# A change to a kernel

A Trainium2 kernel in Tile for eight cores. Each change is traced through the code before it is run; then its result is given, and at the end why.

## The inputs

From the reference program:

~~~python
D_MODEL = 2048
BATCH = 1
SEQ = 256
DEPTH = 2
RET_HEAD_DIM = 256
RET_HEADS = (D_MODEL // 2) // RET_HEAD_DIM
RET_WIDTH = RET_HEADS * RET_HEAD_DIM
RET_CHUNK = 128
POOL_WINDOWS = (2, 4, 8, 16)
POOL_WIDTH = D_MODEL - RET_WIDTH
POOL_GROUP = POOL_WIDTH // len(POOL_WINDOWS)
EVEN_IN = 4 * RET_WIDTH + POOL_WIDTH
ATTN_HEAD_DIM = 64
ATTN_Q_HEADS = D_MODEL // ATTN_HEAD_DIM
ATTN_KV_HEADS = ATTN_Q_HEADS // 8
ATTN_GROUP = ATTN_Q_HEADS // ATTN_KV_HEADS
ATTN_Q_WIDTH = ATTN_Q_HEADS * ATTN_HEAD_DIM
ATTN_KV_WIDTH = ATTN_KV_HEADS * ATTN_HEAD_DIM
ODD_IN = ATTN_Q_WIDTH + 2 * ATTN_KV_WIDTH
WINDOW = 128
ATTN_BLOCK = 128
D_FF = 5632
CONV_WIDTH = 3
N_EVEN = (DEPTH + 1) // 2
N_ODD = DEPTH // 2
DEEPNORM_ALPHA = (2 * DEPTH) ** 0.25
DEEPNORM_BETA = (8 * DEPTH) ** -0.25
LN_EPS = 1e-5
kernel_name = 'hybrid_retention_pool_swa_sink_convffn'
_drawn_inputs = setup_float32
def setup_float32(seed: int = 0) -> dict:
    key = jax.random.key(0)
    ks = jax.random.split(key, 16)
    def nrm(k, shape, scale):
        return jax.random.normal(k, shape, jnp.float32) * scale
    return {
        'x': nrm(ks[0], (BATCH, SEQ, D_MODEL), 1.0),
        'ln_gain': 1.0 + nrm(ks[1], (DEPTH, 2, D_MODEL), 0.02),
        'ln_bias': nrm(ks[2], (DEPTH, 2, D_MODEL), 0.02),
        'even_w_in': nrm(ks[3], (N_EVEN, D_MODEL, EVEN_IN), D_MODEL ** -0.5),
        'pool_w': nrm(ks[4], (N_EVEN, len(POOL_WINDOWS), POOL_GROUP, POOL_GROUP), POOL_GROUP ** -0.5),
        'pool_scale': 1.0 + nrm(ks[5], (N_EVEN, POOL_WIDTH), 0.1),
        'even_w_out': nrm(ks[6], (N_EVEN, D_MODEL, D_MODEL), DEEPNORM_BETA * D_MODEL ** -0.5),
        'attn_w_qkv': nrm(ks[7], (N_ODD, D_MODEL, ODD_IN), D_MODEL ** -0.5),
        'attn_b_qkv': nrm(ks[8], (N_ODD, ODD_IN), 0.02),
        'attn_sinks': nrm(ks[9], (N_ODD, ATTN_Q_HEADS), 0.5),
        'attn_w_out': nrm(ks[10], (N_ODD, ATTN_Q_WIDTH, D_MODEL), DEEPNORM_BETA * ATTN_Q_WIDTH ** -0.5),
        'ffn_w_in': nrm(ks[11], (DEPTH, D_MODEL, 2 * D_FF), D_MODEL ** -0.5),
        'ffn_conv_w': nrm(ks[12], (DEPTH, CONV_WIDTH, 2 * D_FF), CONV_WIDTH ** -0.5),
        'ffn_conv_b': nrm(ks[13], (DEPTH, 2 * D_FF), 0.02),
        'ffn_w_out': nrm(ks[14], (DEPTH, D_FF, D_MODEL), DEEPNORM_BETA * D_FF ** -0.5),
    }
def setup_float32(seed=0):
    import zlib
    import numpy as np
    out = dict(_drawn_inputs(seed))
    spreads = {}
    factors = {'attn_b_qkv': 8.0, 'attn_sinks': 5.103, 'ffn_conv_b': 6.075}
    for name, (base, spread) in spreads.items():
        noise = np.random.default_rng([zlib.crc32(name.encode()), seed]).standard_normal(out[name].shape)
        drawn = base * np.exp(spread * noise) if base else spread * noise
        out[name] = jnp.asarray(drawn.astype(out[name].dtype))
    for name, factor in factors.items():
        out[name] = (out[name] * factor).astype(out[name].dtype)
    return out
def setup_inputs():
    return {k: jnp.asarray(v).astype(jnp.bfloat16) for k, v in setup_float32(0).items()}
~~~

## The kernel

This version passes the check below.

~~~python
import math
import numpy as np
import ml_dtypes
import concourse.bass as bass
from concourse import mybir
from concourse.libnrt import (
    TRN2_NUM_CORES_PER_NODE,
    PhysicalAddress,
    get_dma_mask_from_physical,
    logical_to_physical_core_id,
)
from concourse.kernels.custom_comms.operand import DstId, remote_transfer
BF = mybir.dt.bfloat16
F32 = mybir.dt.float32
ALU = mybir.AluOpType
AF = mybir.ActivationFunctionType
AX = mybir.AxisListType
D = 2048
S = 256
KB = D // 128
ALPHA = float((2 * 2) ** 0.25)
EPS = 1e-5
FF = 5632
FC = FF // 8
NCH = 2
N = S // NCH
NG = N + 2
IN_FLIGHT = 1100 * 1024
ALLC = ("core_a", "core_b", "hbm")
PAIR = ("core_a", "core_b")
def input_shard_spec():
    return {
        "even_w_in": (None, "hbm", None),
        "pool_w": (None, PAIR, None, "hbm"),
        "pool_scale": (None, ALLC),
        "attn_sinks": (None, ALLC),
        "attn_w_out": (None, ALLC, None),
        "ffn_w_out": (None, ALLC, None),
    }
def _tables():
    j = np.arange(128)[:, None].astype(np.float64)
    i = np.arange(128)[None, :].astype(np.float64)
    dec = np.zeros((4, 128, 256))
    pool = np.zeros((4, 128, 384))
    for h in range(4):
        lg = math.log1p(-(2.0 ** (-5.0 - h)))
        sc = 256.0 ** -0.5
        dec[h, :, :128] = np.where(i >= j, np.exp(lg * np.maximum(i - j, 0)), 0.0) * sc
        dec[h, :, 128:] = np.exp(lg * (128 + i - j)) * sc
        w = (2, 4, 8, 16)[h]
        t = np.arange(256)[None, :]
        s = np.arange(256)[:, None]
        p = ((s <= t) & (s > t - w)) / np.minimum(t + 1, w) - (s == t)
        pool[h, :, :256] = p[:128]
        pool[h, :, 256:] = p[128:, 128:]
    slopes = (2.0 ** (-8.0 / 32)) ** np.arange(1, 33)
    slo = np.broadcast_to(slopes.reshape(8, 1, 4), (8, 128, 4)).astype(np.float32)
    hi = slo.astype(ml_dtypes.bfloat16).astype(np.float32)
    slo = np.concatenate([hi, slo - hi], axis=2)
    qi = np.arange(128)[:, None]
    kj = np.arange(256)[None, :]
    delta = 128 + qi - kj
    nd = np.where((delta >= 0) & (delta < 128), -delta, -1e30)
    return (
        dec.astype(np.float32),
        pool.astype(ml_dtypes.bfloat16),
        np.ascontiguousarray(slo).astype(np.float32),
        nd.astype(ml_dtypes.bfloat16),
        np.eye(128).astype(ml_dtypes.bfloat16),
    )
def _pair_plan():
    plans = []
    for slot in (0, 1):
        phys = [logical_to_physical_core_id(lg, slot, trn_type="TRN2") for lg in range(TRN2_NUM_CORES_PER_NODE)]
        to = {}
        for lg, ps in enumerate(phys):
            pd = phys[lg ^ 1]
            to[ps] = (pd, get_dma_mask_from_physical(ps, pd))
        plans.append(to)
    return plans
def kernel(tc, ins, outs):
    nc = tc.nc
    out = outs[0]
    G = [list(range(8))]
    dec_np, pool_np, slo_np, nd_np, id_np = _tables()
    dec_d = nc.inline_tensor(dec_np, name="dec_t")
    pool_d = nc.inline_tensor(pool_np, name="pool_t")
    slo_d = nc.inline_tensor(slo_np, name="slo_t")
    nd_d = nc.inline_tensor(nd_np, name="nd_t")
    id_d = nc.inline_tensor(id_np, name="id_t")
    blk_np = np.kron(np.eye(16), np.full((8, 8), 1.0 / 8)).astype(np.float32)
    blk_d = nc.inline_tensor(blk_np, name="blk_t")
    ET = mybir.EngineType
    with (
        tc.sbuf_pool(name="const", bufs=1) as cp,
        tc.sbuf_pool(name="win", bufs=4) as wip,
        tc.sbuf_pool(name="win1", bufs=2) as wip1,
        tc.sbuf_pool(name="win2", bufs=2) as wip2,
        tc.sbuf_pool(name="wout", bufs=8) as wop,
        tc.sbuf_pool(name="act", bufs=1) as ap_,
        tc.sbuf_pool(name="tmp", bufs=2) as tp,
        tc.sbuf_pool(name="tmp1", bufs=1) as tp1,
        tc.sbuf_pool(name="tmp3", bufs=3) as tp3,
        tc.psum_pool(name="ps", bufs=5) as pp,
        tc.psum_pool(name="ps2", bufs=2) as pp2,
        tc.psum_pool(name="ps3", bufs=1) as pp3,
    ):
        flight = []
        def wait_for(d, name, reason):
            tc.add_manual_dep(d.ins, name,
                              mybir.DependencyInfo(mybir.DependencyClass.Sync, mybir.DependencyReason.DATA), reason=reason)
        def ld(out, in_, limit=IN_FLIGHT):
            d = nc.sync.dma_start(out=out, in_=in_)
            size = 2 * math.prod(out.shape)
            left = limit - size
            for prev, n in reversed(flight):
                if left < n:
                    wait_for(d, prev, "few loads in flight")
                    break
                left -= n
            flight.append((d.ins.name, size))
            return d
        queue = []
        def later(out, in_):
            queue.append((out, in_))
        def pump(size=None, after=None, limit=IN_FLIGHT):
            while queue and (size is None or size > 0):
                o, i = queue.pop(0)
                d = ld(o, i, limit)
                if after is not None:
                    wait_for(d, after.ins.name, "behind an exchange")
                    after = None
                if size is not None:
                    size -= 2 * math.prod(o.shape)
        ident = cp.tile([128, 128], BF, name="ident")
        ld(out=ident[:], in_=id_d[:, :])
        pid = nc.sync.partition_id()
        pair = pid // 2
        half = pid % 2
        krows = lambda a: a.rearrange("(k p) c -> p k c", p=128)
        xin_t = wop.tile([128, D], BF, name="wout")
        xin = [xin_t[:, c * 1024:(c + 1) * 1024] for c in range(NCH)]
        for c in range(NCH):
            ld(out=xin[c], in_=ins["x"][0, c * N:(c + 1) * N, bass.ds(half * 1024, 1024)])
        ewin = ins["even_w_in"]
        win0 = []
        for g, ks in enumerate(((0, 2, 4), (4, 8))):
            t = wip1.tile([128, 8192], BF, name="win1") if g == 0 else wip2.tile([128, 7168], BF, name="win2")
            tv = t[:, 0:5120].rearrange("p (k c) -> p k c", k=4)
            for k, e in zip(ks, ks[1:]):
                rows = slice(k * 128, e * 128)
                for b in range(5):
                    ld(out=tv[:, k - 4 * g:e - 4 * g, b * 256:(b + 1) * 256],
                       in_=krows(ewin[0, rows, bass.ds(b * 1024 + pair * 256, 256)]))
            win0 += [tv[:, k, :] for k in range(4)]
        dec = cp.tile([128, 256], F32, name="dec")
        ld(out=dec[:], in_=dec_d[bass.ds(pair, 1), :, :].rearrange("o p f -> (o p) f"))
        pmat = cp.tile([128, 384], BF, name="pmat")
        ld(out=pmat[:], in_=pool_d[bass.ds(pair, 1), :, :].rearrange("o p f -> (o p) f"))
        pw = cp.tile([128, 2, 128], BF, name="pw")
        ld(out=pw[:], in_=krows(ins["pool_w"][0, 0, :, :]))
        psc_b = cp.tile([128, 1], BF, name="psc_b")
        ld(out=psc_b[:], in_=ins["pool_scale"][0, :].rearrange("(p b) -> p b", b=1))
        ewo = ins["even_w_out"]
        wout0 = []
        for k in range(2):
            t = wop.tile([128, D], BF, name="wout")
            later(out=t[:], in_=ewo[0, bass.ds(k * 1024 + pid * 128, 128), :])
            wout0.append(t[:])
        snd_t = ap_.tile([128, NCH, 8, 2 * N], BF, name="snd")
        snd = [snd_t[:, c] for c in range(NCH)]
        PW = 1280
        snd_f = snd_t[:].rearrange("p c r f -> p (c r f)")
        psnd = snd_f[:, 0:2 * PW].rearrange("p (c f) -> p c f", c=2)
        xo_in = snd_f[:, 2 * PW:2 * PW + NCH * 256].rearrange("p (c f) -> p c f", c=NCH)
        later(out=xo_in, in_=ins["x"][0, :, bass.ds(pid * 256, 256)].rearrange("(c p) f -> p c f", p=N))
        slo = cp.tile([128, 8], F32, name="slo")
        later(out=slo[:], in_=slo_d[bass.ds(pid, 1), :, :].rearrange("o p f -> (o p) f"))
        nd = cp.tile([128, 256], BF, name="nd")
        later(out=nd[:], in_=nd_d[:, :])
        lnr = tp1.tile([128, 4, 2 * N], BF, name="a1")[0:4, 0:2, :]
        for gi, nm in enumerate(("ln_gain", "ln_bias")):
            ld(out=lnr[:, gi, :], in_=ins[nm][:, :, bass.ds(pid * 256, 256)].rearrange("l s f -> (l s) f"))
        def load_conv(l):
            t = cp.tile([8, FC], BF, name=f"cwr{l}")
            for b in range(2):
                later(out=t[b * 4:b * 4 + 3, :], in_=ins["ffn_conv_w"][l, :, bass.ds(b * FF + pid * FC, FC)])
                later(out=t[b * 4 + 3:b * 4 + 4, :], in_=ins["ffn_conv_b"][l:l + 1, bass.ds(b * FF + pid * FC, FC)])
            return t
        def load_ffn_in(l):
            fw = ins["ffn_w_in"]
            cwr = load_conv(l)
            win = []
            for g, (c0, n, kk) in enumerate(((0, 256, 4), (256, 448, 2))):
                if g == 0:
                    ts = [wip.tile([128, 4096], BF, name="win") for b in range(2)]
                else:
                    ts = [wip1.tile([128, 8192], BF, name="win1"), wip2.tile([128, 7168], BF, name="win2")]
                tv = [t[:].rearrange("p (k c) -> p k c", k=KB) for t in ts]
                for b in range(2):
                    for k in range(0, KB, kk):
                        later(out=tv[b][:, k:k + kk, 0:n],
                              in_=krows(fw[l, k * 128:(k + kk) * 128, bass.ds(b * FF + pid * FC + c0, n)]))
                win.append(tv)
            return win, cwr
        def load_ffn_out(l):
            wo = []
            for k in range(6):
                n = 128 if k < 5 else 64
                t = wop.tile([128, D], BF, name="wout")
                for h in range(2):
                    later(out=t[0:n, h * 1024:(h + 1) * 1024],
                       in_=ins["ffn_w_out"][l, k * 128:k * 128 + n, h * 1024:(h + 1) * 1024])
                wo.append(t[:])
            return wo
        ffn0 = load_ffn_in(0)
        wo0 = load_ffn_out(0)
        n_ffn0 = len(queue)
        wq = cp.tile([128, KB, 384], BF, name="wq")
        qw = ins["attn_w_qkv"]
        for k in range(0, KB, 4):
            later(out=wq[:, k:k + 4, 0:256], in_=krows(qw[0, k * 128:(k + 4) * 128, bass.ds(pid * 256, 256)]))
            later(out=wq[:, k:k + 4, 256:320], in_=krows(qw[0, k * 128:(k + 4) * 128, bass.ds(2048 + pair * 64, 64)]))
            later(out=wq[:, k:k + 4, 320:384], in_=krows(qw[0, k * 128:(k + 4) * 128, bass.ds(2304 + pair * 64, 64)]))
        bq = cp.tile([128, 3], BF, name="bq")
        bqi = ins["attn_b_qkv"]
        later(out=bq[:, 0:2], in_=bqi[0, bass.ds(pid * 256, 256)].rearrange("(b p) -> p b", p=128))
        for hh in range(2):
            later(out=bq[hh * 64:hh * 64 + 64, 2:3],
               in_=bqi[0, bass.ds(2048 + hh * 256 + pair * 64, 64)].rearrange("(p i) -> p i", i=1))
        snk_b = cp.tile([128, 4], BF, name="snk_b")
        later(out=snk_b[:], in_=ins["attn_sinks"][0:1, :].broadcast_to((128, 4)))
        wao = []
        for k in range(2):
            t = wop.tile([128, D], BF, name="wout")
            later(out=t[:], in_=ins["attn_w_out"][0, k * 128:(k + 1) * 128, :])
            wao.append(t[:])
        sg = [ap_.tile([128, 256], BF, name=f"sg{c}") for c in range(NCH)]
        ones = cp.tile([128, 128], BF, name="ones")
        identf = cp.tile([128, 128], F32, name="identf")
        nhalf = cp.tile([128, 1], F32, name="nhalf")
        lng_b = cp.tile([128, 2, 4, 2], BF, name="lng_b")
        lng = cp.tile([128, 2, 4, 2], F32, name="lng")
        lnga = cp.tile([128, 2, 2], F32, name="lnga")
        psc = cp.tile([128, 1], F32, name="psc")
        nsnk = cp.tile([128, 4], F32, name="nsnk")
        diag = cp.tile([128, 8, 128], BF, name="diag")
        bqf = cp.tile([128, 3], F32, name="bqf")
        snk = cp.tile([128, 4], F32, name="snk")
        cwf = cp.tile([128, 4, 11], F32, name="cwf")
        dummy = cp.tile([128, 1], F32, name="dummy")
        rs = [ap_.tile([128, 8, 2 * N], BF, name=f"rs{c}") for c in range(NCH)]
        ag = [ap_.tile([128, 8, 2, NG], BF, name=f"ag{c}") for c in range(NCH)]
        zs = [ap_.tile([128, 2, NG], BF, name=f"zs{c}") for c in range(NCH)]
        RM = [ap_.tile([128, 2, N], F32, name=f"RM{c}") for c in range(NCH)]
        base = [ap_.tile([128, N], BF, name=f"base{c}") for c in range(NCH)]
        corr = ap_.tile([128, 12, N], BF, name="corr")
        halo = ap_.tile([128, 6, 2, 2], BF, name="halo")
        sr = [ap_.tile([128, 8, 2], F32, name=f"sr{c}") for c in range(NCH)]
        prcv = [ap_.tile([128, PW], BF, name=f"prcv{c}") for c in range(NCH)]
        xo = [ap_.tile([128, 2, N], BF, name=f"xo{c}") for c in range(NCH)]
        xt = [prcv[c][:, 0:256].rearrange("p (m f) -> p m f", m=8) for c in range(NCH)]
        Pt = [prcv[c][:, 256:1280].rearrange("p (h k) -> p h k", h=4) for c in range(NCH)]
        mm = nc.tensor.matmul
        pst = pp3.tile([128, 512], F32, name="pst")
        def warm(n):
            for _ in range(2 * n):
                mm(pst[:, 384:512], ones[:], ones[:], start=True, stop=True)
        def acc():
            return pp.tile([128, 512], F32, name="acc")
        def table(func):
            nc.scalar.activation(dummy[:], nhalf[:], func)
        with (
            tc.collective(
                replica_groups=G,
                shared_outs=[t[:] for t in rs] + [t[:] for t in ag] + [t[:] for t in sr] + [t[:] for t in prcv],
                sems=4 * NCH * 3 + NCH,
            ) as cc,
            tc.manual_schedule(engines={ET.PE, ET.DVE, ET.Activation, ET.Pool}),
        ):
            sems = list(cc.sems)
            nc.vector.memset(ones[:], 1.0)
            warm(18)
            nc.vector.memset(nhalf[:], -0.5)
            for c in range(NCH):
                nc.gpsimd.memset(base[c][:], 0.0)
            nc.gpsimd.memset(corr[:], 0.0)
            table(AF.Silu)
            nc.gpsimd.tensor_copy(identf[:], ident[:])
            def xk(c, kb):
                return ag[c][:, kb // 2, kb % 2, :]
            xT = [ag[c][:].rearrange("p r b n -> p (r b) n")[:, :, 0:N] for c in range(NCH)]
            for c in range(NCH):
                for g4 in range(2):
                    pt = pp2.tile([128, 4, N], BF, name="tr")
                    for q in range(4):
                        kb = g4 * 4 + q
                        nc.tensor.transpose(pt[:, q, :], xin[c][:, kb * 128:(kb + 1) * 128], ident[:])
                    eng = nc.vector.tensor_copy if g4 % 2 == 0 else nc.scalar.copy
                    eng(xT[c][:, g4 * 4:g4 * 4 + 4, :], pt[:])
                    warm(4)
            pt = pp2.tile([128, 4, N], BF, name="tr")
            for gi in range(2):
                for b in range(2):
                    nc.tensor.transpose(pt[:, gi * 2 + b, 0:4], lnr[:, gi, b * 128:(b + 1) * 128], ident[0:4, 0:4])
            nc.vector.tensor_copy(lng_b[:], pt[:, :, 0:4].rearrange("p (g b) l -> p g l b", g=2))
            nc.gpsimd.tensor_copy(lng[:], lng_b[:])
            nc.gpsimd.tensor_scalar(lnga[:], lng[:, :, 2, :], ALPHA, None, ALU.mult)
            pqk = [acc() for _ in range(NCH)]
            pvg = [acc() for _ in range(NCH)]
            pu = acc()
            for k in range(KB // 2):
                for c in range(NCH):
                    for m in range(4):
                        mm(pqk[c][:, m * N:(m + 1) * N], win0[k][:, m * 128:(m + 1) * 128], xT[c][:, k, :],
                           start=(k == 0 and m == 0), stop=(k == KB // 2 - 1), skip_group_check=True)
                    mm(pvg[c][:], xT[c][:, k, :], win0[k][:, 512:1024], start=(k == 0), stop=(k == KB // 2 - 1))
                    mm(pu[:, c * 256:(c + 1) * 256], xT[c][:, k, :], win0[k][:, 1024:1280],
                       start=(k == 0 and c == 0), stop=(k == KB // 2 - 1), skip_group_check=True)
            ffn1 = load_ffn_in(1)
            warm(24)
            pump(800 * 1024)
            hs, last = [], {}
            for c in range(NCH):
                nc.scalar.copy(psnd[:, c, 0:512], pqk[c][:])
                nc.vector.tensor_copy(psnd[:, c, 512:1024], pvg[c][:])
                last["p2p"] = nc.scalar.copy(psnd[:, c, 1024:1280], pu[:, c * 256:(c + 1) * 256])
            pump(2200 * 1024, after=last["p2p"])
            plans = _pair_plan()
            for c in range(NCH):
                psem = sems[4 * NCH * 3 + c]
                for arm in tc.SwitchCoreId(
                    [ET.Pool], n=TRN2_NUM_CORES_PER_NODE if plans[0] == plans[1] else 4 * TRN2_NUM_CORES_PER_NODE
                ):
                    pd, mask = plans[arm.node_id_4 & 1][arm.pa.phys]
                    pa_ = PhysicalAddress.from_phys(pd)
                    cc.remote_dma_fused([remote_transfer(
                        dst_ids=[DstId(rid=pa_.rid, pnc=pa_.pnc)], dma_engine_mask=mask,
                        remote_sem=psem.sem, src=psnd[:, c, :], dst=prcv[c][:])])
                cc.wait_inc(psem, 16, acquire=[prcv[c][:]])
            for c in range(NCH):
                h = prcv[c]
                nc.vector.tensor_add(h[:], psnd[:, c, :], h[:])
                hs.append(h)
            for c in range(NCH):
                nc.scalar.activation(sg[c][:], hs[c][:, 768:1024], AF.Silu)
            table(AF.Gelu)
            nc.gpsimd.tensor_copy(psc[:], psc_b[:])
            own = nc.tensor.partition_id()
            own = (own % 2) * 128
            def residual_in(c):
                pt = pp2.tile([128, 4, N], BF, name="tr")
                for b in range(2):
                    nc.tensor.transpose(pt[:, b, :], xo_in[:, c, b * 128:(b + 1) * 128], ident[:])
                nc.vector.tensor_copy(xo[c][:], pt[:, 0:2, :])
            def out_proj(c, ys, ws, by_token=False):
                po = [acc() for _ in range(4)]
                first = len(ys) - 2
                def part(g4, lo, hi):
                    for q in range(4):
                        m = ((g4 // 2) * 4 + q) * 2 + g4 % 2 if by_token else g4 * 4 + q
                        for i in range(lo, hi):
                            mm(po[g4][:, q * N:(q + 1) * N], ws[i][:, m * 128:(m + 1) * 128], ys[i],
                               start=(i == 0 and q == 0), stop=(i == len(ys) - 1), skip_group_check=True)
                if first:
                    for g4 in range(4):
                        part(g4, 0, first)
                for g4 in range(4):
                    part(g4, first, len(ys))
                    eng = nc.vector.tensor_copy if g4 % 2 == 0 else nc.scalar.copy
                    if by_token:
                        m8 = (g4 // 2) * 4
                        to = snd[c].rearrange("p s (b t m) -> p s b t m", b=2, t=16)[:, :, g4 % 2, :, m8:m8 + 4]
                        eng(to, po[g4][:].rearrange("p (q s t) -> p s t q", q=4, s=8))
                    else:
                        last["out"] = eng(snd[c][:, 2 * g4:2 * g4 + 2, :].rearrange("p a b -> p (a b)"), po[g4][:])
                    yield
            def exchange_ln(si, c, pe_sum):
                s0, s1, s2 = sems[(si * NCH + c) * 3:(si * NCH + c) * 3 + 3]
                inc = cc.remote_dma_broadcast_einops(rs[c][:], snd[c][:], remote_sem=s0,
                                                     rearrange="R p S f -> S p R f")
                cc.wait_inc(s0, inc, acquire=[rs[c][:]])
                nc.gpsimd.tensor_copy(zs[c][:, :, N:NG].rearrange("p b g -> p g b"), lng_b[:, :, si, :])
                yield
                if pe_sum:
                    pz = acc()
                    for r in range(8):
                        mm(pz[:, 0:2 * N], ident[:], rs[c][:, r, :], start=(r == 0), stop=(r == 7))
                    total = pz[:, 0:2 * N]
                else:
                    a1 = tp1.tile([128, 4, 2 * N], BF, name="a1")
                    nc.vector.tensor_add(a1[:], rs[c][:, 0:4, :], rs[c][:, 4:8, :])
                    a2 = tp1.tile([128, 2, 2 * N], BF, name="a2")
                    nc.vector.tensor_add(a2[:], a1[:, 0:2, :], a1[:, 2:4, :])
                    a3 = tp.tile([128, 2 * N], BF, name="a3")
                    nc.vector.tensor_add(a3[:], a2[:, 0, :], a2[:, 1, :])
                    total = a3[:]
                z = tp.tile([128, 2, N], BF, name="z")
                nc.vector.scalar_tensor_tensor(z[:].rearrange("p a b -> p (a b)"),
                                               xo[c][:].rearrange("p a b -> p (a b)"), ALPHA, total,
                                               ALU.mult, ALU.add)
                nc.scalar.mul(zs[c][:, 0, 0:N], z[:, 0, :], lng[:, 0, si, 0:1])
                last["z"] = nc.vector.tensor_scalar(zs[c][:, 1, 0:N], z[:, 1, :], lng[:, 0, si, 1:2], None, ALU.mult)
                inc = cc.remote_dma_broadcast_einops(
                    ag[c][:].rearrange("p r b n -> p r (b n)"), zs[c][:].rearrange("p b n -> p (b n)"),
                    remote_sem=s2, repeat="R p f -> S p R f")
                cc.wait_inc(s2, inc, acquire=[ag[c][:]])
                zq = tp.tile([128, 2, N], BF, name="zq")
                nc.scalar.activation(zq[:], z[:], AF.Square)
                yield
                for j, src in enumerate((z, zq)):
                    for b in range(2):
                        mm(pst[:, j:j + 1], src[:, b, :], ones[:, 0:1], start=(b == 0), stop=(b == 1))
                row = tp.tile([128, 2], F32, name="row")
                nc.scalar.mul(row[:], pst[:, 0:2], 1.0 / D)
                inc = cc.remote_dma_broadcast_einops(sr[c][:], row[:], remote_sem=s1, repeat="R p f -> S p R f")
                cc.wait_inc(s1, inc, acquire=[sr[c][:]])
                yield
                sm = tp.tile([128, 2], F32, name="sm")
                nc.vector.tensor_reduce(sm[:], sr[c][:].rearrange("p r f -> p f r"), AX.X, ALU.add)
                nv = tp.tile([128, 1], F32, name="nv")
                nc.vector.scalar_tensor_tensor(nv[:], sm[:, 0:1], sm[:, 0:1], sm[:, 1:2], ALU.mult, ALU.subtract)
                ve = tp.tile([128, 1], F32, name="ve")
                nc.vector.tensor_scalar(ve[:], nv[:], -1.0, EPS, ALU.mult, ALU.add)
                rm = tp.tile([128, 4], F32, name="rm")
                nc.gpsimd.tensor_tensor(rm[:, 0:1], ve[:], nhalf[:], ALU.pow)
                nc.vector.tensor_scalar(rm[:, 2:3], sm[:, 0:1], -1.0, None, ALU.mult)
                nc.vector.tensor_mul(rm[:, 3:4], ve[:], rm[:, 0:1])
                nc.vector.tensor_mul(rm[:, 1:2], rm[:, 2:3], rm[:, 0:1])
                yield
                mm(pst[0:2, 256:384], rm[:, 2:4], identf[:], start=True, stop=True)
                for j in range(2):
                    mm(pst[:, j * N:(j + 1) * N], rm[:, j:j + 1].broadcast_to((128, 128)), identf[:], start=True, stop=True)
                nc.vector.tensor_copy(base[c][0:2, :], pst[0:2, 256:384])
                rmf = RM[c][:].rearrange("p a n -> p (a n)")
                nc.scalar.copy(rmf, pst[:, 0:2 * N])
                yield
                bc = lambda t, j: t[:, j * N:(j + 1) * N].rearrange("p (o n) -> p o n", o=1).broadcast_to((128, 2, N))
                t1 = tp1.tile([128, 2, N], F32, name="t1")
                nc.gpsimd.tensor_mul(t1[:], z[:], bc(rmf, 0))
                nc.gpsimd.tensor_add(t1[:], t1[:], bc(rmf, 1))
                if si < 2:
                    for b in range(2):
                        nc.gpsimd.tensor_scalar(xo[c][:, b, :], t1[:, b, :], lng[:, 0, si, b:b + 1],
                                                lng[:, 1, si, b:b + 1], ALU.mult, ALU.add)
                else:
                    xs = xo[c][:].rearrange("p b n -> p (b n)").rearrange("p (s b t) -> p s b t", s=8, b=2)
                    for b in range(2):
                        nc.gpsimd.tensor_scalar(xs[:, :, b, :], t1[:, b, :].rearrange("p (s t) -> p s t", s=8),
                                                lnga[:, 0, b:b + 1], lnga[:, 1, b:b + 1], ALU.mult, ALU.add)
                    sx = sems[(3 * NCH + c) * 3 + 1]
                    inc = cc.remote_dma_broadcast_einops(
                        xt[c], xo[c][:].rearrange("p b n -> p (b n)").rearrange("p (s f) -> p s f", s=8),
                        remote_sem=sx, rearrange="R p S f -> S p R f")
                    cc.wait_inc(sx, inc, acquire=[xt[c]])
                yield
            def finish_ln(c):
                s0, _, s2 = sems[(3 * NCH + c) * 3:(3 * NCH + c) * 3 + 3]
                inc = cc.remote_dma_broadcast_einops(rs[c][:], snd[c], remote_sem=s0, rearrange="R p S f -> S p R f")
                cc.wait_inc(s0, inc, acquire=[rs[c][:]])
                xq = tp.tile([128, 2, N], BF, name="z")
                for b in range(2):
                    nc.gpsimd.tensor_copy(xq[:, b, :].rearrange("p (t m) -> p t m", m=8),
                                          xt[c].rearrange("p m (b t) -> p b t m", b=2)[:, b, :, :])
                yield
                z = acc()
                for b in range(2):
                    mm(z[:, b * 128:(b + 1) * 128], xq[:, b, :], ident[:],
                       start=(b == 0), stop=False, skip_group_check=True)
                for r in range(8):
                    for b in range(2):
                        mm(z[:, b * 128:(b + 1) * 128], rs[c][:, r, b * 128:(b + 1) * 128], ident[:],
                           start=False, stop=(r == 7), skip_group_check=True)
                bst = tp.tile([128, 6], F32, name="bst")
                nc.vector.bn_stats(bst[:], z[:, 0:256])
                mv = tp.tile([128, 2], F32, name="mv")
                nc.vector.bn_aggr(mv[:], bst[:])
                nc.vector.scalar_tensor_tensor(mv[:, 1:2], mv[:, 0:1], mv[:, 0:1], mv[:, 1:2], ALU.mult, ALU.add)
                yield
                mm(pst[:, 0:2], dec[:, 0:128], mv[:], start=True, stop=True)
                sm = tp.tile([128, 2], F32, name="sm")
                nc.vector.tensor_copy(sm[:], pst[:, 0:2])
                nv = tp.tile([128, 1], F32, name="nv")
                nc.vector.scalar_tensor_tensor(nv[:], sm[:, 0:1], sm[:, 0:1], sm[:, 1:2], ALU.mult, ALU.subtract)
                ve = tp.tile([128, 1], F32, name="ve")
                nc.vector.tensor_scalar(ve[:], nv[:], -1.0, EPS, ALU.mult, ALU.add)
                rr = tp.tile([128, 1], F32, name="rr")
                nc.gpsimd.tensor_tensor(rr[:], ve[:], nhalf[:], ALU.pow)
                t1 = tp1.tile([128, 2, N], F32, name="t1")
                t1f = t1[:].rearrange("p b n -> p (b n)")
                nc.vector.scalar_tensor_tensor(t1f, z[:, 0:256], sm[:, 0:1], sg[0][:], ALU.subtract, ALU.mult)
                yield
                ft = tp.tile([128, 256], BF, name="a3")
                nc.vector.scalar_tensor_tensor(ft[:], t1f, rr[:, 0:1], sg[1][:], ALU.mult, ALU.add)
                got = ag[c][:].rearrange("p r b n -> p r (b n)")[:, :, 0:256]
                inc = cc.remote_dma_broadcast_einops(got, ft[:], remote_sem=s2, repeat="R p f -> S p R f")
                cc.wait_inc(s2, inc, acquire=[got])
                nc.sync.dma_start(out=out[0, c * N:(c + 1) * N, :].flatten().rearrange("(r p f) -> p r f", r=8, p=128),
                                  in_=got)
                yield
            def run(gen):
                for _ in gen:
                    pass
            ys = [[ap_.tile([128, N], BF, name=f"y{c}_{i}") for i in range(6)] for c in range(NCH)]
            def norm_rows(ph, slots, nb, bias=None):
                wc = tp.tile([128, 3, 2], BF, name="wc")
                cols = ph.rearrange("p (b n) -> p b n", n=NG)[:, :, N:NG]
                if bias is None:
                    nc.vector.tensor_copy(wc[:, 0:nb, :], cols)
                else:
                    nc.vector.tensor_copy(wc[:, 0:nb, 0:1], cols[:, :, 0:1])
                    nc.vector.tensor_add(wc[:, 0:nb, 1], cols[:, :, 1], bias)
                yield
                pt = pp2.tile([128, 4, N], BF, name="tr")
                for b in range(nb):
                    nc.tensor.transpose(pt[0:2, b, :], wc[:, b, :], ident[:])
                nc.scalar.copy(corr[0:2, slots:slots + nb, :], pt[0:2, 0:nb, :])
                yield
            def ffn_in(win, seq):
                def main(c, i, b, ph):
                    nn = NG if c == 0 else N
                    for k in range(KB):
                        if i < 2:
                            w = win[0][b][:, k, i * 128:(i + 1) * 128]
                        elif i < 5:
                            w = win[1][b][:, k, (i - 2) * 128:(i - 1) * 128]
                        else:
                            w = win[1][0][:, k, 384:512]
                        mm(ph[:, b * NG:b * NG + nn], w, xk(c, k)[:, 0:nn], start=(k == 0 and b == 0),
                           stop=(k == KB - 1), skip_group_check=True)
                def corrected(c, i, ph):
                    for b in range(2 if i < 5 else 1):
                        mm(ph[:, b * NG:b * NG + N], corr[:, 2 * i + b, :], base[c][:], start=False, stop=True,
                           skip_group_check=True)
                def conv(c, i, ph):
                    nb = 2 if i < 5 else 1
                    hb = tp3.tile([128, 2, 2 + N], BF, name="hb")
                    nc.scalar.copy(hb[:, 0:nb, 0:2], halo[:, i, 0:nb, :])
                    nc.vector.tensor_mul(hb[:, 0:nb, 2:2 + N],
                                         ph[:, 0:nb * NG].rearrange("p (b n) -> p b n", n=NG)[:, :, 0:N],
                                         RM[c][:, 0:1, :].broadcast_to((128, nb, N)))
                    cis = [b * 5 + i if i < 5 else 10 for b in range(nb)]
                    t0 = tp.tile([128, 2, N], BF, name="cv")
                    t2 = tp.tile([128, 2, N], BF, name="cx")
                    for b, ci in enumerate(cis):
                        nc.scalar.activation(t0[:, b, :], hb[:, b, 2:2 + N], AF.Identity, scale=cwf[:, 2, ci:ci + 1],
                                             bias=cwf[:, 3, ci:ci + 1])
                        nc.gpsimd.tensor_scalar(t2[:, b, :], hb[:, b, 0:N], cwf[:, 0, ci:ci + 1], None, ALU.mult)
                    if c == 0:
                        nc.scalar.copy(halo[:, i, 0:nb, :], hb[:, 0:nb, N:N + 2])
                    yield
                    t1 = tp.tile([128, 2, N], BF, name="cw")
                    for b, ci in enumerate(cis):
                        nc.vector.tensor_scalar(t1[:, b, :], hb[:, b, 1:1 + N], cwf[:, 1, ci:ci + 1], None, ALU.mult)
                    nc.vector.tensor_add(t0[:, 0:nb, :], t0[:, 0:nb, :], t1[:, 0:nb, :])
                    nc.vector.tensor_add(t1[:, 0:nb, :], t0[:, 0:nb, :], t2[:, 0:nb, :])
                    hc = [t1[:, b, :] for b in range(2)]
                    m = 128 if i < 5 else 64
                    ge = tp.tile([128, N], BF, name="ge")
                    nc.scalar.activation(ge[0:m, :], hc[0][0:m, :], AF.Gelu)
                    if i < 5:
                        val = hc[1]
                    else:
                        nc.vector.tensor_copy(hc[1][0:64, :], hc[0][64:128, :])
                        val = hc[1][0:64, :]
                    yield
                    nc.vector.tensor_mul(ys[c][i][0:m, :], ge[0:m, :], val)
                    yield
                ahead, late = None, []
                def convolve():
                    for g in late:
                        next(g)
                        next(g)
                    late.clear()
                def evacuate(r):
                    late.append(conv(*r))
                    next(late[-1])
                for c, i in seq:
                    ph = acc()
                    main(c, i, 0, ph)
                    convolve()
                    yield
                    if ahead:
                        next(ahead[3])
                    if i < 5:
                        main(c, i, 1, ph)
                    if ahead:
                        corrected(*ahead[:3])
                    ahead_new = None
                    if c == 0:
                        nb = 2 if i < 5 else 1
                        rows = norm_rows(ph[:, 0:nb * NG], 2 * i, nb)
                        next(rows)
                        ahead_new = (c, i, ph, rows)
                    else:
                        corrected(c, i, ph)
                    if ahead:
                        evacuate(ahead[:3])
                    if c == 1:
                        evacuate((c, i, ph))
                    ahead = ahead_new
                    yield
                if ahead:
                    next(ahead[3])
                    corrected(*ahead[:3])
                    evacuate(ahead[:3])
                convolve()
            def mixer(c, res):
                qT = lambda b, cc_: hs[cc_][:, b * N:(b + 1) * N]
                kT = lambda b, cc_: hs[cc_][:, 256 + b * N:256 + (b + 1) * N]
                ps = acc()
                for j in range(c + 1):
                    for b in range(2):
                        mm(ps[:, j * N:(j + 1) * N], kT(b, j), qT(b, c), start=(b == 0), stop=(b == 1))
                pq = acc()
                for b in range(2):
                    for j in range(c + 1):
                        off = 256 if j == 1 else c * 128
                        mm(pq[:, b * N:(b + 1) * N], hs[j][:, 1024 + b * 128:1152 + b * 128], pmat[:, off:off + 128],
                           start=(j == 0), stop=(j == c))
                sT = tp.tile([128, 2, N], BF, name="pT")
                for j in range(c + 1):
                    dd = dec[:, 0:128] if j == c else dec[:, 128:256]
                    nc.vector.tensor_mul(sT[:, j, :], ps[:, j * N:(j + 1) * N], dd)
                pl = tp.tile([128, 2, N], BF, name="yat")
                nc.scalar.copy(pl[:].rearrange("p a b -> p (a b)"), pq[:, 0:2 * N])
                yield
                py = acc()
                for j in range(c + 1):
                    mm(py[:, 0:256], sT[:, j, :], hs[j][:, 512:768], start=(j == 0), stop=(j == c))
                pz = acc()
                for b in range(2):
                    mm(pz[:, 0:N], pw[:, b, :], pl[:, b, :], start=(b == 0), stop=(b == 1))
                yp = tp.tile([128, N], BF, name="yp")
                nc.scalar.mul(yp[:], pz[:, 0:N], psc[:, 0:1])
                bst = tp.tile([128, 6], F32, name="bst")
                nc.vector.bn_stats(bst[:], py[:, 0:256])
                mv = tp.tile([128, 2], F32, name="mv")
                nc.vector.bn_aggr(mv[:], bst[:])
                ve = tp.tile([128, 1], F32, name="ve")
                nc.vector.tensor_scalar(ve[:], mv[:, 1:2], EPS, None, ALU.add)
                rr = tp.tile([128, 1], F32, name="rr")
                nc.gpsimd.tensor_tensor(rr[:], ve[:], nhalf[:, 0:1], ALU.pow)
                yc = tp1.tile([128, 256], F32, name="yc")
                nc.vector.scalar_tensor_tensor(yc[:], py[:, 0:256], mv[:, 0:1], sg[c][:], ALU.subtract, ALU.mult)
                yg = tp.tile([128, 256], BF, name="yg")
                nc.vector.tensor_scalar(yg[:], yc[:], rr[:, 0:1], None, ALU.mult)
                yield
                pt = pp2.tile([128, 4, N], BF, name="tr")
                nc.tensor.transpose(pt[:, 0, :], yg[:, bass.ds(own, 128)], ident[:])
                yr = tp.tile([128, N], BF, name="yr")
                nc.vector.tensor_copy(yr[:], pt[:, 0, :])
                res += [yr[:], yp[:]]
                yield
            exs = {}
            def start(si, c, pe_sum=True):
                exs[si, c] = exchange_ln(si, c, pe_sum) if si < 3 else finish_ln(c)
                next(exs[si, c])
            def step(si, c):
                next(exs[si, c])
            y0, y1 = [], []
            m0, m1 = mixer(0, y0), mixer(1, y1)
            next(m0)
            next(m0)
            warm(4)
            next(m1)
            next(m0)
            run(out_proj(0, y0, wout0))
            start(0, 0)
            pump(1024 * 1024, after=last["out"])
            residual_in(0)
            next(m1)
            step(0, 0)
            pump(256 * 1024, after=last["z"])
            next(m1)
            residual_in(1)
            for n, _ in enumerate(out_proj(1, y1, wout0)):
                if n == 1:
                    step(0, 0)
            for gi, nm in enumerate(("ln_gain", "ln_bias")):
                for t in range(16):
                    later(out=sg[gi][t * 8:t * 8 + 8, :], in_=ins[nm][1, 1, :].rearrange("(m f) -> m f", m=8))
            later(out=dec[:, 0:128], in_=blk_d[:, :])
            start(0, 1)
            pump(after=last["out"])
            qa = ap_.tile([128, 4, N], BF, name="qa")
            kv = ap_.tile([128, S], BF, name="kv")
            va_ = ap_.tile([128, NCH, 64], BF, name="va_")
            def attn_prep():
                nc.gpsimd.memset(qa[64:128, :, :], 0.0)
                nc.gpsimd.tensor_copy(snk[:], snk_b[:])
                nc.gpsimd.tensor_scalar(nsnk[:], snk[:], -1.0, None, ALU.mult)
                for j in range(8):
                    nc.gpsimd.tensor_scalar(diag[:, j, :], ident[:], slo[:, j:j + 1], None, ALU.mult)
            def ffn_prep(win, wo):
                nc.gpsimd.memset(halo[:], 0.0)
                nc.gpsimd.memset(wo[5][64:128, :], 0.0)
                for c in range(NCH):
                    nc.gpsimd.memset(ys[c][5][64:128, :], 0.0)
                pt = pp2.tile([128, 4, N], BF, name="tr")
                ptf = pt[:].rearrange("p a b -> p (a b)")
                for i in range(6):
                    w = 128 if i < 5 else 64
                    nc.tensor.transpose(ptf[0:w, i * 8:i * 8 + 8], win[1][:, i * 128:i * 128 + w], ident[0:8, 0:8])
                nc.vector.tensor_copy(cwf[:, :, 0:10].rearrange("p q (b i) -> p i b q", b=2),
                                      ptf[:, 0:40].rearrange("p (i b q) -> p i b q", i=5, b=2))
                for b in range(2):
                    nc.vector.tensor_copy(cwf[b * 64:b * 64 + 64, :, 10], ptf[0:64, 40 + b * 4:44 + b * 4])
            def pack_tail(win):
                nc.vector.tensor_copy(win[0][1][0][:, :, 448:512], win[0][1][1][:, :, 384:448])
            ya = [[y[:] for y in ys[c]] for c in range(NCH)]
            ffn_prep(ffn0, wo0)
            warm(4)
            seq = [(0, 0), (0, 1), (1, 0), (1, 1)] + [(c, i) for c in range(2) for i in range(2, 6)]
            for n, _ in enumerate(ffn_in(ffn0[0], seq)):
                if n == 0:
                    step(0, 0)
                if n == 1:
                    step(0, 0)
                    step(0, 1)
                if n in (2, 3, 4):
                    step(0, 1)
                if n == 13:
                    pack_tail(ffn0)
                if n == 16:
                    attn_prep()
            table(AF.Exp)
            step(0, 0)
            run(out_proj(0, ya[0], wo0))
            start(1, 0, pe_sum=False)
            step(0, 1)
            for n, _ in enumerate(out_proj(1, ya[1], wo0)):
                if n == 0:
                    step(1, 0)
                if n in (2, 3):
                    step(1, 0)
            start(1, 1, pe_sum=False)
            wo1 = load_ffn_out(1)
            pump()
            def attn_chunk(c):
                nk = (c + 1) * N
                k0 = 128 if c == 0 else 0
                hg = 4 if c == 0 else 2
                sc = [acc() for _ in range(4 // hg)]
                pss = [sc[h // hg][:, (h % hg) * nk:(h % hg + 1) * nk] for h in range(4)]
                for h in range(4):
                    first = (h == 0) if c == 0 else (h % 2 == 0)
                    for j in range(2):
                        mm(pss[h], diag[:, j * 4 + h, :], nd[:, k0:256], start=(first and j == 0), stop=False,
                           skip_group_check=True)
                pa = acc()
                nn = NG if c == 0 else N
                yield
                for m in range(3):
                    for k in range(KB):
                        mm(pa[:, m * NG:m * NG + nn], wq[:, k, m * 128:(m + 1) * 128], xk(c, k)[:, 0:nn],
                           start=(k == 0 and m == 0), stop=(k == KB - 1), skip_group_check=True)
                    if c == 0 and m == 1:
                        g = norm_rows(pa[:, 0:2 * NG], 0, 2, bq[:, 0:2])
                        next(g)
                if c == 0:
                    next(g)
                    g = norm_rows(pa[:, 2 * NG:3 * NG], 2, 1, bq[:, 2:3])
                    next(g)
                    next(g)
                yield
                for m in range(3):
                    mm(pa[:, m * NG:m * NG + N], corr[:, m, :], base[c][:], start=False, stop=True, skip_group_check=True)
                nc.vector.tensor_mul(kv[:, c * N:(c + 1) * N], pa[:, 2 * NG:2 * NG + N], RM[c][:, 0, :])
                for h in range(4):
                    pb, m = (h % 2) * 64, h // 2
                    nc.vector.scalar_tensor_tensor(qa[0:64, h, :], pa[pb:pb + 64, m * NG:m * NG + N], 0.125,
                                                   RM[c][pb:pb + 64, 0, :], ALU.mult, ALU.mult)
                warm(5)
                ptt = pp2.tile([128, 4, N], BF, name="tr")
                nc.tensor.transpose(ptt[:, 0, :], kv[:, c * N:(c + 1) * N], ident[:])
                nc.scalar.copy(va_[:, c, :], ptt[:, 0, 64:128])
                mx = tp.tile([128, 4], F32, name="mx")
                nm = tp.tile([128, 4], F32, name="nm")
                ls = tp.tile([128, 4], F32, name="ls")
                es = tp.tile([128, 4], F32, name="es")
                rd = tp.tile([128, 4], F32, name="rd")
                for h in range(4):
                    mm(pss[h], qa[:, h, :], kv[:, 0:nk], start=False, stop=True,
                       skip_group_check=True)
                P = Pt[c]
                for g in range(0, 4, hg):
                    nc.vector.tensor_reduce(mx[:, g:g + hg], sc[g // hg][:].rearrange("p (h k) -> p h k", h=hg), AX.X, ALU.max)
                    nc.vector.scalar_tensor_tensor(nm[:, g:g + hg], mx[:, g:g + hg], -1.0, nsnk[:, g:g + hg], ALU.mult, ALU.min)
                    for h in range(g, g + hg):
                        nc.scalar.activation(P[:, h, 0:nk], pss[h], AF.Exp, bias=nm[:, h:h + 1], accum_out=ls[:, h:h + 1])
                nc.vector.tensor_add(es[:], snk[:], nm[:])
                nc.scalar.activation(es[:], es[:], AF.Exp)
                yield
                if c == 1:
                    warm(8)
                po = acc()
                ptt = None
                hp = 4 // (c + 1)
                for g in range(0, 4, hp):
                    ptt = pp2.tile([128, 4, N], BF, name="tr")
                    for h in range(g, g + hp):
                        for j in range(c + 1):
                            nc.tensor.transpose(ptt[:, (h - g) * (c + 1) + j, :], P[:, h, j * N:(j + 1) * N], ident[:])
                    pT = tp.tile([128, 4, N], BF, name="pT4")
                    for e in range(2):
                        eng = nc.vector.tensor_copy if e == 0 else nc.scalar.copy
                        eng(pT[:, 2 * e:2 * e + 2, :], ptt[:, 2 * e:2 * e + 2, :])
                    for h in range(g, g + hp):
                        for j in range(c + 1):
                            mm(po[:, h * 64:(h + 1) * 64], pT[:, (h - g) * (c + 1) + j, :], va_[:, j, :],
                               start=(j == 0), stop=(j == c))
                nc.vector.tensor_add(rd[:], ls[:], es[:])
                nc.vector.reciprocal(rd[:], rd[:])
                yt = tp.tile([128, 4, 64], BF, name="yg")
                nc.vector.tensor_mul(yt[:], po[:, 0:256].rearrange("p (h d) -> p h d", h=4),
                                     rd[:].rearrange("p (h o) -> p h o", o=1).broadcast_to((128, 4, 64)))
                ptt = pp2.tile([128, 4, N], BF, name="tr")
                for m in range(2):
                    nc.tensor.transpose(ptt[:, m, :], yt[:].rearrange("p h d -> p (h d)")[:, m * 128:(m + 1) * 128], ident[:])
                yat = tp.tile([128, 2, N], BF, name="yat")
                nc.vector.tensor_copy(yat[:], ptt[:, 0:2, :])
                yield from out_proj(c, [yat[:, 0, :], yat[:, 1, :]], wao)
            a0, a1 = attn_chunk(0), attn_chunk(1)
            next(a0)
            warm(10)
            step(1, 0)
            next(a0)
            step(1, 1)
            step(1, 0)
            next(a0)
            step(1, 1)
            next(a1)
            next(a1)
            step(1, 1)
            for n, _ in enumerate(a0):
                if n == 1:
                    step(1, 1)
                    step(1, 1)
                if n == 2:
                    next(a1)
            start(2, 0, pe_sum=False)
            table(AF.Gelu)
            ffn_prep(ffn1, wo1)
            step(2, 0)
            for n, _ in enumerate(a1):
                if n in (0, 2):
                    step(2, 0)
            pack_tail(ffn1)
            start(2, 1, pe_sum=False)
            g = ffn_in(ffn1[0], [(0, i) for i in range(6)] + [(1, i) for i in range(6)])
            for n, _ in enumerate(g):
                if n == 0:
                    step(2, 0)
                if n in (1, 3, 6, 8):
                    step(2, 1)
                if n == 13:
                    step(2, 0)
                if n == 15:
                    run(out_proj(0, ya[0], wo1, True))
                    start(3, 0)
                if n in (18, 20, 22):
                    step(3, 0)
            step(2, 1)
            for n, _ in enumerate(out_proj(1, ya[1], wo1, True)):
                if n == 20:
                    step(3, 0)
            start(3, 1)
            for _ in range(3):
                step(3, 1)
~~~

## The check

Each version is built for the chip and then run in the instruction-level simulator with its race detector on. The run must end, and the outputs must be finite and agree with the reference within bounds. A version can fail by a data race, a semaphore race, a deadlock, NaN or inf, wrong values, a read of memory that it has not written, or a refusal by the build. The simulator fills memory that was never written with NaN and refuses most reads of bytes that still belong to an earlier tile. Tile gives a tile its slot at its first write; tiles of one tag take their slots in the order in which the code first writes them, while other ready work may be reordered; a deadlock over slots is found when the kernel is built. The race detector takes semaphore waits and drains, with what follows from them, as order. Queue order serves between TensorE's matmuls and transposes, except in the row-tile case below; on another engine it does not order a compute instruction's write after an earlier compute instruction's read, whatever the distance. It also counts as data races, when nothing orders them, two engines on one PSUM bank and 32-partition quadrant, reads included; two matmuls from different row tiles of one tiling mode into one bank and quadrant; and two Pool instructions in which different Q7 cores both read or both write the same 16 partitions, the cores being counted from each operand's start partition. A wait on an engine's compute instruction covers its earlier compute instructions. Most reads of SBUF or PSUM bytes last written under another tensor's name are refused, padding included.

## Change 1, to the kernel above

~~~diff
--- before.py
+++ after.py
@@ -678,8 +678,8 @@
                 if n == 1:
                     step(0, 0)
             for gi, nm in enumerate(("ln_gain", "ln_bias")):
-                for t in range(16):
-                    later(out=sg[gi][t * 8:t * 8 + 8, :], in_=ins[nm][1, 1, :].rearrange("(m f) -> m f", m=8))
+                later(out=sg[gi][:].rearrange("(t m) f -> t m f", t=16),
+                      in_=ins[nm][1, 1:2, :].rearrange("o (m f) -> o m f", m=8).broadcast_to((16, 8, 256)))
             later(out=dec[:, 0:128], in_=blk_d[:, :])
             start(0, 1)
             pump(after=last["out"])
~~~

### Trace

1. The diff has one hunk. It replaces 32 loads (two tiles, sixteen 8-partition slices each) by two loads. Each destination is `sg[gi]`, [128, 256] bf16 in pool `act`, viewed as [16, 8, 256]. Each source is row [1, 1] of `ln_gain` or `ln_bias`, viewed as [1, 8, 256] and broadcast to [16, 8, 256]. No pool tag, PSUM bank or collective semaphore changes. The entries of `queue` fall by 30.

2. Does the source name the right elements? `ins[nm][1, 1:2, :]` is [1, 2048]. The split gives element (o, m, f) = m*256 + f, and the broadcast gives the first dimension step 0 with count 16. At t=0, m=0 it reads 0..255; at t=7, m=3 it reads 768..1023; at t=15, m=7 it reads 1792..2047. These are the values that the removed slices read. The Trainium skill's DMA page allows a source to repeat. The source closes.

3. Do size and order in the queue hold? `size = 2 * math.prod(out.shape)` is 2*16*8*256 = 65536 bytes per load, the same as 16 loads of 4096. `left = limit - size` stays positive against 1126400. The call `pump(after=last["out"])` puts its wait only on the first popped load and empties the queue, as before. The load of `dec[:, 0:128]` still follows both. Sixteen dependencies per tile become one, on the whole view. This closes.

4. Is an earlier reader of `sg` still in front? `mixer` reads `sg[c][:]` in its second section. For c=0 that ran at the second `next(m0)`, and for c=1 at the second `next(m1)`, after `pump(256 * 1024, after=last["z"])`. Both come before the new `later` calls in code order. Tile tracks the access through the tile, so the load waits on that read. This closes.

5. Is the destination legal and correctly addressed? `sg[gi][:].rearrange("(t m) f -> t m f", t=16)` has dim 0 stepping 8 partitions with count 16, then dim 1 stepping one whole partition with count 8, then 256 elements. The removed form `sg[gi][t * 8:t * 8 + 8, :]` had the 8 partitions as dim 0. Can the new view be folded to 128 partitions? On the destination alone t and m are uniform. On the source t steps 0 and m steps 256, so no common folding exists and the transfer keeps three dimensions.

6. The Trainium skill's DMA page covers an SBUF-side pattern whose non-leading dimension steps whole partitions. It builds and runs, but the DGE takes the partition from dim 0 only and applies later steps inside that partition's row. The exemption is a destination walked through a DGE shape register; no printed line asks for one. The load is `nc.sync.dma_start(out=out, in_=in_)`, so it takes the HWDGE path.

7. By that rule, the first trip t=0 writes m=0 to partition 0 and m=1..7 to partition 0 at 512, 1024, ..., 3584 bytes past the row's start, beyond the 512-byte tile. A middle trip t=7 does the same on partition 56, and the last, t=15, on partition 120. In `sg[gi]` only partitions 0, 8, ..., 120 get m=0. The other 112 are not reached through this tile.

8. What do those 112 hold? `nc.scalar.activation(sg[c][:], hs[c][:, 768:1024], AF.Silu)` wrote all 128 partitions of the same tile earlier. They are therefore finite, under the same name, and not NaN. The bytes past the row belong to whichever `act` tiles follow; the slot layout is not printed, so damage there, or a refusal or race through it, is possible but cannot be placed.

9. Who reads them? `finish_ln` multiplies by `sg[0][:]` and adds `sg[1][:]` over all 128 partitions, as the final gain and bias. With gain near 1.0 replaced by SiLU gate values on 112 of 128 partitions, the stored output differs grossly. This holds for both chunks.

10. Do the remaining places hold? `dec[:, 0:128]` is loaded as before, and the descriptors, 128 runs of 512 bytes per load, are far below 65535. These close.

11. Forecast: the source, sizes and order are sound, and the fault is the destination's second dimension stepping partitions. Wrong final gain and bias come on every schedule if the access is carried out as the skill states. A refusal over the neighbouring bytes ranks below, because it depends on the layout. A pass remains possible only if the pattern is walked flat.

Verdict before the run: it gives wrong values (chance of passing: 36 in 100).

### Result

The version read memory that it had not written, or went out of bounds.

~~~text
concourse.bass_interp.WorkerFailure: Worker process crashed during simulation: 1 (exit code 1), 2 (exit code 1), 3 (exit code 1), 4 (exit code 1), 5 (exit code 1), 6 (exit code 1), 7 (exit code 1), 8 (exit code 1)
Worker 1 raised ValueError: sg0_186: access pattern [[2048, 16], [1, 2048]] at element offset 0, with 2-byte elements, spans bytes [0, 4096) of each partition, counted from the tensor's first byte there, but the tensor's bytes there are [0, 512). On trn2 a run past the end does not wrap into the next partition: it lands on whatever is allocated after the tensor in the same one. Keep the access inside the tensor, or allocate one tensor that covers the whole range
(The other workers' errors are in this exception's `raised`, and on stderr.)
~~~

## Trying a fix

Step 7 found it. `sg0_186` is `sg[0]`, and bytes [0, 512) are its row. Dimensions m and f merged into `[1, 2048]`, spanning [0, 4096), under dim 0 `[2048, 16]`. The repair needs destinations whose dim 0 carries every partition; doubling supplies them in five loads per tile.

~~~diff
--- before.py
+++ after.py
@@ -679,6 +679,7 @@
                     step(0, 0)
             for gi, nm in enumerate(("ln_gain", "ln_bias")):
-                later(out=sg[gi][:].rearrange("(t m) f -> t m f", t=16),
-                      in_=ins[nm][1, 1:2, :].rearrange("o (m f) -> o m f", m=8).broadcast_to((16, 8, 256)))
+                later(out=sg[gi][0:8, :], in_=ins[nm][1, 1, :].rearrange("(m f) -> m f", m=8))
+                for n in (8, 16, 32, 64):
+                    later(out=sg[gi][n:2 * n, :], in_=sg[gi][0:n, :])
             later(out=dec[:, 0:128], in_=blk_d[:, :])
             start(0, 1)
~~~

The first load fills partitions 0 to 7, and four copies double them to 128, so partition 8t+m holds slice m. Both sides keep one-row partition steps and stay inside 512 bytes. Ten loads replace the original 32. The new risk is a chain of SBUF-to-SBUF copies, each reading what earlier DMAs wrote. Tile should put completion waits between them, since the copies are recorded in that order when `pump` empties `queue`. Chance of passing: 88 in 100.

The patched version passed the check.

The pass confirms that the ten loads stay in bounds and that the detector finds the doubling chain ordered; the patched version was not run on a chip. The patch cures the fault: dim 0 alone steps partitions in each load. It gives up part of the change: `queue` falls by 22 entries instead of 30, and each of the four copies per tile depends on the loads before it.

## Why change 1 failed

The deciding rule is on the Trainium skill's DMA page: an SBUF-side pattern takes its partition from dim 0 only. A chip would run the load and mis-address it: 16 partitions would each have 3584 bytes written into whatever follows, and 112 partitions of `sg[gi]` would keep the SiLU values. Before the change, `sg[gi][t * 8:t * 8 + 8, :]` held the partitions in dim 0, so each run ended with its row.

The trace in hindsight. Steps 5 to 7 found the cause and its arithmetic. The ranking failed. Step 8 left the overrun at "a refusal or race through it, is possible but cannot be placed", and step 11 ranked refusal below wrong values "because it depends on the layout". It does not: the bound is the tensor's own 512 bytes, printed as `ap_.tile([128, 256], BF, name=f"sg{c}")`, and step 7 had already passed it. The access is measured against those bytes alone, so the simulation refuses the load before `finish_ln` can use what it loads, on every layout.

The 36 given to a pass was also too high once the skill's rule had been applied; "walked flat" contradicts it. Step 5's three dimensions are not the form in the message, where m and f are one run; the bytes covered are the same. In that form step 10's 128 runs of 512 bytes are 16 runs of 4096, still far below the limit. Step 4 also misplaced a call: the second `next(m1)` stands before `pump(256 * 1024, after=last["z"])`, and the one after it is the third; the read of `sg[1]` still comes before the new loads, so its conclusion holds.

To carry over. When a DMA's SBUF-side pattern splits the tile's partition axis so that a later dimension steps partitions, compute the bytes each dim-0 partition would cover and compare them with the tile's row. Where the dimensions merge into one run, as here, an overrun is an out-of-bounds access: the simulator refuses it before any wrong value is read, while a chip runs it.
